# A change to a kernel

A Trainium2 kernel in Tile. Each change is traced through the code before it is run; then its result is given, and at the end why.

## The inputs

From the reference program:

~~~python
D_MODEL = 1024
BATCH = 1
SEQ = 512
DEPTH = 1
N_META = 16
BLOCK = 128
WINDOW = 128
ATTN_PAD = BLOCK - N_META
ATTN_WIDTH = D_MODEL // 2
HEAD_DIM = 64
N_Q_HEADS = ATTN_WIDTH // HEAD_DIM
N_KV_HEADS = 2
GQA = N_Q_HEADS // N_KV_HEADS
KV_WIDTH = N_KV_HEADS * HEAD_DIM
SSM_WIDTH = D_MODEL - ATTN_WIDTH
SSM_CH = 16
SSM_GROUPS = SSM_WIDTH // SSM_CH
SSM_STATE = 64
DT_MIN = 0.001
DT_MAX = 0.1
IN_WIDTH = ATTN_WIDTH + 2 * KV_WIDTH + SSM_WIDTH
PEER_HEADS = 8
PEER_N_KEYS = 128
PEER_EXPERTS = PEER_N_KEYS * PEER_N_KEYS
PEER_TOPK = 16
PEER_DK = 256
PEER_HALF = PEER_DK // 2
PEER_CHUNK = 256
NORM_EPS = 1e-6
MASK_VALUE = -1e30
DEPTH_2 = 2
MEM_LEN = 256
MLA_HEADS = 8
MLA_NOPE = 64
MLA_ROPE = 32
MLA_V = 64
MLA_Q_RANK = 384
MLA_KV_RANK = 256
ROPE_BASE = 10000.0
NSA_HEADS = 8
NSA_KV_HEADS = 2
NSA_GROUP = NSA_HEADS // NSA_KV_HEADS
NSA_DH = 64
CMP_STRIDE = 16
CMP_BLOCK = 2 * CMP_STRIDE
CMP_HIDDEN = 128
SEL_BLOCK = 64
N_SEL = 16
WINDOW_2 = 512
FORCED_SCORE = 1e4
def setup_inputs(seed=0):
    out = dict(first_inputs(seed))
    for name, value in second_inputs(seed + 1).items():
        if name != "x":
            out[name + "_2"] = value
    return out
def setup_inputs(seed=0):
    import zlib
    import numpy as np
    out = dict(_drawn_inputs(seed))
    spreads = {}
    factors = {'q_norm_g': 3.576,
     'k_norm_g': 3.127,
     'attn_sinks': 8.0,
     'ssm_a_re': 8.0,
     'ssm_glu_b': 5.518,
     'attn_out_g': 3.29,
     'ssm_out_g': 3.267,
     'norm2_g': 2.985,
     'ln_in_g_2': 2.73,
     'ln_mem_g_2': 8.0,
     'ln_mem_b_2': 5.564,
     'mla_cq_g_2': 8.0,
     'mla_ckv_g_2': 8.0,
     'nsa_pe_k_2': 8.0,
     'nsa_w1_k_2': 3.614,
     'nsa_b1_k_2': 8.0,
     'nsa_w2_k_2': 3.664,
     'nsa_pe_v_2': 8.0,
     'nsa_b1_v_2': 8.0,
     'ffn_conv_b_2': 6.519}
    for name, (base, spread) in spreads.items():
        noise = np.random.default_rng([zlib.crc32(name.encode()), seed]).standard_normal(out[name].shape)
        drawn = base * np.exp(spread * noise) if base else spread * noise
        out[name] = jnp.asarray(drawn.astype(out[name].dtype))
    for name, factor in factors.items():
        out[name] = (out[name] * factor).astype(out[name].dtype)
    return out
~~~

## The kernel

This version passes the check below. Parts that the changes do not touch are left out, as marked.

~~~python
import math
from contextlib import ExitStack
from itertools import chain
import numpy as np
import concourse.bass as bass
import concourse.bacc as bacc
import concourse.tile as tile
from concourse import mybir
from concourse.bass_utils import run_bass_kernel_spmd
F32 = mybir.dt.float32
F32R = mybir.dt.float32r
BF16 = mybir.dt.bfloat16
U32 = mybir.dt.uint32
AF = mybir.ActivationFunctionType
OP = mybir.AluOpType
AX = mybir.AxisListType
S = 512
NM = 16
L = S + NM
D = 1024
HALVES = (0, NM + S // 2), (NM + S // 2, L)
KC = D // 128
TT = S // 128
# ... lines 24 to 40 left out
def constants():
# ... lines 42 to 54 left out
    mm = np.zeros((128, 4, 2), np.float32)
# ... lines 56 to 60 left out
    dist = 384 + p[:, None] - k[None, :]
# ... lines 62 to 82 left out
def pack(i):
# ... lines 84 to 158 left out
    for n, names in PACKS.items():
        o[n] = np.concatenate([o.pop(k).reshape(128, -1) for k, _ in names], axis=1)
    return {k: np.ascontiguousarray(v) for k, v in o.items()}
class Stream:
    def __init__(self, k, ahead=2):
        self.k, self.ahead = k, ahead
        self.src, self.raw, self.got = [], {}, {}
        self.n_load = self.n_split = self.n_used = 0
        self.lo_eng = None
        self.wide = {}
    def add(self, aps, wide=(), where=None):
# ... lines 170 to 172 left out
    def _load(self, upto):
        while self.n_load < min(upto, len(self.src)):
            t = self.k.p0.tile([128, 1024], F32, tag="wraw", name="wraw", bufs=self.k.RAW)
# ... lines 176 to 178 left out
    def _split(self, upto):
        while self.n_split < min(upto, len(self.src)):
            n = self.n_split
            self._load(n + 1)
            t = self.raw.pop(n)
            if n in self.wide:
                hi, lo = self.wide[n]()
            else:
                hi = self.k.p0.tile([128, 1024], F32R, tag="whi", name="whi", bufs=self.ahead + 1)
                lo = self.k.p0.tile([128, 1024], F32R, tag="wlo", name="wlo", bufs=self.ahead + 1)
            self.k.split_sb(t, hi, lo, self.lo_eng)
            self.got[n] = (hi, lo)
            self.n_split += 1
            self._load(n + 1 + self.k.RAW)
    def next(self, held=0):
# ... lines 194 to 196 left out
        return self.got.pop(n)
class Kernel:
    RAW = 3
    LAST = 5
    NP = 10
# ... lines 202 to 208 left out
    def split_sb(self, src, hi, lo, eng=None):
        self.nc.scalar.copy(hi, src)
        (eng or self.nc.vector).tensor_tensor(lo, src, hi.bitcast(F32), op=OP.subtract)
    def mm3(self, out, l, r, start, stop):
        mm = self.nc.tensor.matmul
        mm(out, l[0], r[0], start=start, stop=False)
        mm(out, l[0], r[1], start=False, stop=False)
        mm(out, l[1], r[0], start=False, stop=stop)
    def load(self, pool, name, shape, src=None, dt=F32, eng=None, tag=None):
        t = pool.tile(shape, dt, name=name, tag=tag or name, bufs=1)
        (eng or self.nc.sync).dma_start(out=t, in_=self.a[name] if src is None else src)
        return t
    def unpack(self, pool, name, eng=None):
        names = PACKS[name]
        t = self.load(pool, name, [128, sum(w for _, w in names)], eng=eng)
# ... lines 224 to 231 left out
    def rstd(self, pool, out, ss, n, eps, tags=None, bufs=1):
        v = self.nc.vector
        shape = list(out.shape)
        w = int(np.prod(shape[1:]))
        tag = f"rs{w}"
        m, t = (pool.tile([128, w], F32, name=tag + c, tag=tags or tag + c, bufs=bufs)[:shape[0]] for c in "mt")
        if len(shape) > 2:
            m, t = (x.rearrange("p (a b) -> p a b", b=shape[2]) for x in (m, t))
        v.tensor_scalar(m, ss, 1.0 / n, eps, op0=OP.mult, op1=OP.add)
        self.nc.scalar.sqrt(t, m)
        v.reciprocal(out, t)
        v.tensor_tensor(t, out, out, op=OP.mult)
        v.tensor_tensor(t, t, m, op=OP.mult)
        v.tensor_scalar(t, t, -0.5, 1.5, op0=OP.mult, op1=OP.add)
        v.tensor_tensor(out, out, t, op=OP.mult)
    def rsqrt1(self, pool, out, x, n, eps):
        g = self.nc.gpsimd
        I32 = mybir.dt.int32
        m, t, y = (pool.tile([128, 1], F32, name="rq" + c, tag="rq" + c, bufs=2) for c in "mty")
        g.tensor_scalar(m, x, 0.5 / n, 0.5 * eps, op0=OP.mult, op1=OP.add)
        g.tensor_scalar(y.bitcast(I32), m.bitcast(I32), -0.5, float(0xdf3759df - 2 ** 32 - 2 ** 22), op0=OP.mult, op1=OP.add)
        for n in range(3):
            g.tensor_tensor(t, y, y, op=OP.mult)
            g.tensor_scalar(t, t, m, 1.5, op0=OP.mult, op1=OP.subtract)
            g.tensor_tensor(out if n == 2 else y, t, y, op=OP.mult)
    def rsqrt(self, pool, out, x, n, eps):
        v = self.nc.vector
        I32 = mybir.dt.int32
        w = out.shape[1]
        m, t, y = (pool.tile([128, 8], F32, name="rw" + c, tag="rw" + c, bufs=2)[:, :w] for c in "mty")
        v.tensor_scalar(m, x, 0.5 / n, 0.5 * eps, op0=OP.mult, op1=OP.add)
        v.tensor_scalar(y.bitcast(I32), m.bitcast(I32), -0.5, float(0xdf3759df - 2 ** 32 - 2 ** 22), op0=OP.mult, op1=OP.add)
        for n in range(3):
            v.tensor_tensor(t, y, y, op=OP.mult)
            v.tensor_tensor(t, t, m, op=OP.mult)
            v.scalar_tensor_tensor(out if n == 2 else y, t, 1.5, y, op0=OP.subtract, op1=OP.mult)
    def run(self):
        tc, nc = self.tc, self.nc
        with ExitStack() as st:
            self.p0 = st.enter_context(tc.tile_pool(name="p0", reuse_waits="tile", bufs=1))
            self.dram = st.enter_context(tc.tile_pool(name="dram", reuse_waits="tile", bufs=1, space=bass.MemoryType.DRAM))
            self.W = Stream(self)
# ... lines 274 to 277 left out
            self.psbufs = {"mm": 3, "T": 3, "o": 2}
            self.ps = st.enter_context(tc.tile_pool(name="ps2", reuse_waits="tile", bufs=1, space=bass.MemoryType.PSUM))
# ... lines 280 to 285 left out
    def consts(self):
        nc, p0 = self.nc, self.p0
# ... lines 288 to 291 left out
        got = self.unpack(p0, "pack1", nc.sync)
        self.iota = got["c_iota"]
# ... lines 294 to 300 left out
        self.p1 = got
# ... lines 302 to 306 left out
        self.ident = p0.tile([128, 128], F32, name="ident")
        nc.vector.tensor_scalar(self.ident, self.iota, self.pidx, None, op0=OP.is_equal)
    def plan(self):
        a, W = self.a, self.W
# ... lines 311 to 331 left out
    def wide_out(self):
        return tuple(self.po.tile([128, 1024], F32R, name="x" + n, tag="x" + n, bufs=self.po_wide) for n in ("hi", "lo"))
# ... lines 334 to 340 left out
    def phase_a(self):
        tc, nc = self.tc, self.nc
        with ExitStack() as st:
            self.pa = st.enter_context(tc.tile_pool(name="pa", reuse_waits="tile", bufs=1))
            self.psbufs = {"mm": 2, "pk": 2, "bu": 2, "y": 1, "oT": 1}
# ... lines 346 to 348 left out
            self.W.lo_eng = None
# ... lines 350 to 353 left out
            for need in ssm:
                have -= need
                while have < 0:
                    c = next(fill, None)
                    if c is None:
                        break
                    have += c
            for _ in fill:
                pass
            self.finish_a()
    def mmtile(self, name="mm", shape=(128, 512)):
        return self.ps.tile(list(shape), F32, tag="mm", name=name, bufs=self.psbufs["mm"])
    def norm_in(self):
# ... lines 367 to 372 left out
        xs = pa.tile([128, TT, D], F32, name="xs", tag="big16")
        g1 = self.p1["g1"]
        for b in range(2):
# ... lines 376 to 396 left out
            for k in range(0, KC, 2):
                pt = self.bank("pk", (128, 2, 256), "pt")
# ... lines 399 to 401 left out
                for j in range(2):
                    hi, lo = self.xnhi[:, k + j, o], self.xnlo[:, k + j, o]
# ... lines 404 to 407 left out
        ps = self.mmtile("pj")
# ... lines 409 to 425 left out
    def ssm_params(self):
        nc, pa = self.nc, self.pa
        v = nc.vector
        are, aim, ldt = (self.p1[n] for n in ("a_re", "a_im", "log_dt"))
# ... lines 430 to 435 left out
        v.tensor_tensor(self.mag, are, dt, op=OP.mult)
# ... lines 437 to 453 left out
        NA, NB = 22, 24
# ... lines 455 to 480 left out
        c1, s1 = self.cosS[:, :, NA + 1], self.nsinS[:, :, NA + 1]
        nr, ni, den, x1, cr, ci = (new(m) for m in ("nr", "ni", "den", "x1", "cr", "ci"))
        v.tensor_tensor(nr, self.mag, c1, op=OP.mult)
        v.tensor_scalar(nr, nr, -1.0, None, op0=OP.add)
        v.scalar_tensor_tensor(ni, self.mag, -1.0, s1, op0=OP.mult, op1=OP.mult)
        v.tensor_tensor(den, are, are, op=OP.mult)
# ... lines 487 to 489 left out
        v.tensor_tensor(cr, nr, are, op=OP.mult)
# ... lines 491 to 493 left out
        v.tensor_tensor(ci, ni, are, op=OP.mult)
# ... lines 495 to 532 left out
    def fill_pad(self, pad, src, a):
        for g2 in range(2):
            rows = slice(g2 * 64, g2 * 64 + 64)
# ... lines 536 to 538 left out
    def ssm(self):
        nc, pa = self.nc, self.pa
        v, g, pe = nc.vector, nc.gpsimd, nc.tensor
        NA, NB = self.NA, self.NB
        new = lambda n, b=2, w=L: pa.tile([128, w], F32, name=n, tag="s_" + n, bufs=b)
        live = {}
# ... lines 545 to 602 left out
        for T in range(17):
# ... lines 604 to 615 left out
    def proj_qkv(self):
# ... lines 617 to 626 left out
        for c in range(4):
# ... lines 628 to 630 left out
            sq = pa.tile([128, L], F32, name="sq", tag="sq", bufs=1)
# ... lines 632 to 638 left out
        self.kz = [pa.tile([128, L], F32, name=f"kz{g}") for g in range(2)]
# ... lines 640 to 643 left out
        for h in range(2):
            hs = slice(h * 264, h * 264 + 264)
            ps = self.proj(w, h * 264, h * 264 + 264)
            sq = pa.tile([128, L], F32, name="sq", tag="sq", bufs=1)
# ... lines 648 to 665 left out
        self.vt = pa.tile([128, TT, 128], F32, name="vt")
# ... lines 667 to 682 left out
    def attention(self):
# ... lines 684 to 689 left out
        for i in range(TT):
            qs = slice(i * 128, i * 128 + 128)
# ... lines 692 to 695 left out
            mx, nm, sm, es, rr = small("mx"), small("nm"), small("sm"), small("es"), small("rr")
# ... lines 697 to 730 left out
            for c in range(4):
                pT = self.mmtile("pT", (128, 2, 2, 128))
                PT = pa.tile([128, 2, 2, 128], F32, name="PT", bufs=2)
# ... lines 734 to 743 left out
            sq = pa.tile([128, 4, 128], F32, name="sqa", tag="sq", bufs=1)
# ... lines 745 to 755 left out
    def memory_in(self):
# ... lines 757 to 765 left out
        for t in range(2):
            self.layer_norm(pa, mem[:, t], mem[:, t], gb[:, 0], gb[:, 1], eng=nc.gpsimd)
            for q in range(2):
                pt = self.mmtile("pt", (128, 4, 128))
# ... lines 770 to 775 left out
    def memory(self):
# ... lines 777 to 781 left out
        for l in range(2):
            for n in range(16):
# ... lines 784 to 794 left out
                else:
                    pt = self.bank("pk", (128, 2, 128), "pt")
# ... lines 797 to 806 left out
    def layer_norm(self, pool, out, x, g, b, eps=1e-5, st=None, eng=None, tail=0):
# ... lines 808 to 829 left out
    def finish_a(self):
# ... lines 831 to 839 left out
        sq = pa.tile([128, 4, S], F32, name="sqz", tag="scr2")
# ... lines 841 to 908 left out
    def to_T(self, src, t, hi, lo, tag="mm"):
        nc = self.nc
        for q in range(2):
            pt = self.bank(tag, (128, 4, 128), "pt")
# ... lines 913 to 918 left out
    def lin_T(self, w, hi, lo, nk=KC, name="pl"):
        ps = self.mmtile(name)
# ... lines 921 to 935 left out
        for _ in top:
# ... lines 937 to 962 left out
    def route(self):
# ... lines 964 to 967 left out
        for t in range(TT):
# ... lines 969 to 1001 left out
            sm = pp.tile([128, 8], F32, name="sm")
# ... lines 1003 to 1048 left out
    def phase_p2(self):
# ... lines 1050 to 1063 left out
        def prep(n):
# ... lines 1065 to 1068 left out
            hi, lo = hl[:, 0], hl[:, 1]
# ... lines 1070 to 1075 left out
        for n in range(128):
# ... lines 1077 to 1082 left out
            ws.append((n, self.W.next(held=0)) + act.pop(n))
            if 128 - self.LAST <= n < 127:
                continue
            for t in range(TT):
                ts = slice(t * 128, t * 128 + 128)
                for m, w, hi, lo in ws:
                    for h in range(2):
                        hs = slice(h * 512, h * 512 + 512)
                        self.mm3(acc[t][h], (hi[:, ts], lo[:, ts]), (w[0][:, hs], w[1][:, hs]), m == 0, m == 127)
                if n == 127:
# ... lines 1093 to 1096 left out
                    if self.stop != "p":
                        self.layer_norm(pp, self.xres[:, t], self.xres[:, t], lnw[:, 0], lnw[:, 1], st=st)
                        self.to_T(self.xres[:, t], t, *self.x0, tag=("T", "o", "mm", "mm")[t])
# ... lines 1100 to 1102 left out
    def block2(self):
        tc, nc = self.tc, self.nc
        with ExitStack() as st:
            self.pb = pb = st.enter_context(tc.tile_pool(name="pb", reuse_waits="tile", bufs=1))
            dist = self.load(pb, "c_dist", [128, S + 12], eng=nc.sync)
            self.dist, self.qsc, self.slope = dist[:, :S], dist[:, S:S + 4], dist[:, S + 4:]
            mask = self.load(pb, "c_mask", [128, 128], tag="mask32", eng=nc.sync)
            self.maskb = pb.tile([128, 128], BF16, name="maskb")
            nc.vector.tensor_copy(self.maskb, mask)
            self.identb = pb.tile([128, 128], BF16, name="identb")
            nc.vector.tensor_copy(self.identb, self.ident)
            self.ones128 = pb.tile([128, 128], F32, name="ones128")
            nc.vector.memset(self.ones128, 1.0)
            X, Y = (self.p0, "T16a", self.p0, "T16b"), (pb, "T16c", pb, "T16d")
            x = self.x0
            for l in range(2):
                x = self.layer(l, x, X, Y)
                X, Y = Y, X
# ... lines 1121 to 1133 left out
    def bank(self, tag, shape=(128, 512), name=None):
        return self.ps.tile(list(shape), F32, tag=tag, name=name or tag, bufs=self.psbufs[tag])
    def pair(self, where, n=KC, name="xT"):
        pa, ta, pb, tb = where
        return (pa.tile([128, n, S], F32R, name=name + "hi", tag=ta),
                pb.tile([128, n, S], F32R, name=name + "lo", tag=tb))
    def xpair(self, where, name="xT"):
        pa, ta, pb, tb = where
        return (pa.tile([128, 2, KC, S // 2], F32R, name=name + "hi", tag=ta),
                pb.tile([128, 2, KC, S // 2], F32R, name=name + "lo", tag=tb))
# ... lines 1144 to 1148 left out
    def split_ps(self, ps, hi, lo):
        self.nc.scalar.copy(hi, ps)
        self.nc.vector.tensor_tensor(lo, ps, hi.bitcast(F32), op=OP.subtract)
    def out_ln(self, act, nk, lnw, x, last=False, spill=False):
# ... lines 1153 to 1155 left out
        held = self.po_ring + self.po_wide
        stats = {}
        for h in range(2):
            acc = [self.bank(("T" if h else "mm") if t < 3 else "o") for t in range(TT)]
# ... lines 1160 to 1170 left out
            if h:
                self.W.lo_eng = self.nc.gpsimd
            ws = [self.W.next(held=max(0, j - self.po_wide)) for j in range(nkp - first)]
            for t in range(TT):
                for j, w in enumerate(ws):
# ... lines 1176 to 1179 left out
                if h:
                    xr = self.xres[:, t]
                    self.layer_norm(self.po, xr, xr, lnw[:, 0], lnw[:, 1], st=stats[t], tail=512 if last and t == TT - 1 else 0)
                    if not last:
                        self.to_T(xr, t, *x)
                    if spill:
                        self.nc.gpsimd.dma_start(out=self.xdram[:, t], in_=xr)
    def layer(self, l, x, X, Y):
        nc, pb = self.nc, self.pb
        with ExitStack() as st:
            self.pl = st.enter_context(self.tc.tile_pool(name=f"pl{l}", reuse_waits="tile", bufs=1))
            with self.scratch():
# ... lines 1192 to 1197 stand in the diff
                self.mla(l, mix)
        ch = lambda x: [[x[p][:, k] for k in range(KC)] for p in range(2)]
        with self.scratch():
            self.po_wide, self.po_ring = 4, 0
            x1 = self.xpair(Y)
            self.out_ln([m[4:] + m[:4] for m in ch(mix)], KC, self.ln_load(f"ln1{l}"), x1)
        self.dump(f"x{l}a", self.xres)
        with ExitStack() as st:
            self.pl = st.enter_context(self.tc.tile_pool(name=f"px{l}", reuse_waits="tile", bufs=1))
# ... lines 1207 to 1214 left out
        with ExitStack() as st:
            self.pl = st.enter_context(self.tc.tile_pool(name=f"pf{l}", reuse_waits="tile", bufs=1))
            with self.scratch():
# ... lines 1218 to 1220 left out
                self.out_ln(hid, 22, self.ln_load(f"ln3{l}"), x3, last=l == 1, spill=l == 0)
        self.dump(f"x{l + 1}", self.xres)
        return x3
    def lin_x(self, hi, lo, head=3, tags=("T", "T", "o")):
        if head:
            ws = [self.W.next(held=j) for j in range(head)]
            ps = [self.bank(tags[n]) for n in range(len(ws))]
            for h in range(2):
                hs = slice(h * 256, h * 256 + 256)
                for w, p in zip(ws, ps):
                    for k in range(KC):
                        ks = slice(k * 128, (k + 1) * 128)
                        self.mm3(p[:, hs], (w[0][:, ks], w[1][:, ks]), (hi[:, h, k], lo[:, h, k]), k == 0, k == KC - 1)
            self.W.lo_eng = None
            yield from ps
        while True:
            yield self.lin_T(self.W.next(), hi, lo)
    def lin2(self, w, hi, lo, nk=KC, off=0, tag="mm"):
        ps = self.bank(tag)
        for k in range(nk):
            ks = slice(off + k * 128, off + (k + 1) * 128)
            self.mm3(ps, (w[0][:, ks], w[1][:, ks]), (hi[:, k], lo[:, k]), k == 0, k == nk - 1)
        return ps
    def proj2(self, l, x, Y):
        nc, pb, pl = self.nc, self.pb, self.pl
        v, pe, act = nc.vector, nc.tensor, nc.scalar
        hi, lo = x
        xw = self.lin_x(hi, lo, tags=("o", "o", "T") if l == 0 else ("T", "T", "o"))
        lin = lambda: next(xw)
        ld = lambda n, s, **k: self.load(pl, f"{n}{l}", s, eng=nc.sync, **k)
        gains = [ld("cq_g", [128, 3]), ld("ckv_g", [128, 2])]
        cqv = Y[2].tile([128, 2, 4, S], F32R, name="cqv", tag=Y[3])
        cq = cqv[:, :, :3]
        ckv = pl.tile([128, 2, 2, S], F32R, name="ckv")
        self.cq, self.ckv = cq, ckv
        rows = []
        for c, g, n in ((cq, gains[0], 3), (ckv, gains[1], 2)):
            sums = self.bank("o", name="sums")
            for i in range(n):
                ps = lin()
                act.activation(c[:, 0, i], ps, AF.Copy, scale=g[:, i:i + 1])
                v.scalar_tensor_tensor(c[:, 1, i], ps, g[:, i:i + 1], c[:, 0, i].bitcast(F32), op0=OP.mult, op1=OP.subtract)
                sq = pl.tile([128, S], F32, name="sq", tag="P", bufs=self.NP)
                act.activation(sq, ps, AF.Square)
                pe.matmul(sums, self.ones128, sq, start=(i == 0), stop=(i == n - 1))
            r = pl.tile([128, S], F32, name=f"rbc{n}")
            self.rstd(pl, r, sums, 128 * n, 1e-6, tags="P", bufs=self.NP)
            rows.append(r)
        rope = pl.tile([128, S], F32, name="rope", tag="P", bufs=self.NP)
        nc.sync.dma_start(out=rope, in_=self.a["c_rope"])
        self.tq = rows[0]
        v.tensor_tensor(self.tq, self.tq, rope, op=OP.mult)
        self.rkv = rows[1]
        pt = self.bank("T", (128, TT, 128))
        for t in range(TT):
            pe.transpose(pt[:, t], self.rkv[:, t * 128:t * 128 + 128], self.ident)
        self.rkc = pl.tile([128, TT], F32, name="rkc")
        v.tensor_copy(self.rkc, pt[:, :, 0])
        ps = lin()
        kr = pl.tile([128, S], F32, name="kr", tag="P", bufs=self.NP)
        t = pl.tile([128, S], F32, name="krt", tag="P", bufs=self.NP)
# ... lines 1282 to 1284 left out
        sg = pl.tile([32, S], F32, name="sg", tag="P", bufs=self.NP)
        act.activation(sg, ps[:32], AF.Sigmoid)
        pt = self.bank("T", (128, TT, 32))
        for t in range(TT):
            pe.transpose(pt[:, t], sg[:, t * 128:t * 128 + 128], self.ident[:32, :32])
        self.gate = pl.tile([128, TT, 32], F32, name="gate")
        v.tensor_copy(self.gate, pt)
        Z = Y[0].tile([128, 2, 2, S + 1], F32, name="Z", tag=Y[1])
        pe_, b1, w2, w1 = {}, {}, {}, {}
        for i, n in enumerate("kv"):
            ps = lin()
            for e in range(2):
                for g in range(2):
                    (act.copy if g else v.tensor_copy)(Z[e * 64:e * 64 + 64, i, g, :S - e], ps[g * 64:g * 64 + 64, e:])
            pe_[n], b1[n], w2[n] = ld(f"pe_{n}", [128, 16]), ld(f"b1_{n}", [128, 1]), ld(f"w2_{n}", [128, 64])
            w1[n] = ld(f"w1_{n}", [128, 16, 128], tag="vt" if n == "k" else "kz")
        hid = []
        for i, n in enumerate("kv"):
            zz = pl.tile([128, 16, 2, 31], F32, name="zz", tag="ptc", bufs=1)
# ... lines 1304 to 1306 left out
            ph = self.bank("T", (128, 2, 31))
# ... lines 1308 to 1312 left out
            hid.append(h)
        self.kT = Y[0].tile([128, 8, S], F32, name="kT", tag=Y[1])
        for h in range(8):
            nc.gpsimd.tensor_copy(self.kT[64:96, h], kr[64:96])
        self.kcb = pl.tile([128, 64], F32, name="kcb")
        nc.gpsimd.memset(self.kcb, 0.0)
        pk = self.bank("T", (128, 64))
        for g in range(2):
            gs = slice(g * 64, g * 64 + 64)
            pe.matmul(pk[gs, g * 32:g * 32 + 32], w2["k"], hid[0][:, g], start=True, stop=True)
            act.copy(self.kcb[gs, g * 32:g * 32 + 32], pk[gs, g * 32:g * 32 + 32])
        vcs = pl.tile([128, 2, 128], F32R, name="vcs")
        nc.gpsimd.memset(vcs.bitcast(F32), 0.0)
        pv = self.bank("T", (128, 64))
        for e in range(2):
            for g in range(2):
                r = slice(32 * (2 * e + g), 32 * (2 * e + g) + 32)
                pe.matmul(pv[r], hid[1][:, g], w2["v"], start=True, stop=True)
                act.copy(vcs[r, g, :64], pv[r])
                v.tensor_tensor(vcs[r, g, 64:], pv[r], vcs[r, g, :64].bitcast(F32), op=OP.subtract)
        self.vcs = vcs
        self.q2 = self.p0.tile([128, 8, S], F32R, name="q2", tag="xres")
        self.pcs = pl.tile([128, 4, S], F32R, name="pcs", tag="ptc")
# ... lines 1336 to 1339 left out
        for c in range(4):
            ps = lin()
            q = pl.tile([128, S], F32, name="q", tag="P", bufs=self.NP)
            act.activation(q, ps, AF.Copy, scale=self.qsc[:, c:c + 1])
            for g in range(2):
                r = slice(g * 64, g * 64 + 64)
                hi = self.q2[:64, 4 * g + c]
                act.copy(hi, q[r])
                v.scalar_tensor_tensor(self.q2[64:, 4 * g + c], ps[r], -0.125 * 2.0 ** (4 * g + c + 1), hi.bitcast(F32),
                                       op0=OP.mult, op1=OP.subtract)
            ps = self.bank("T", (128, TT, 64))
# ... lines 1351 to 1356 left out
            mx, sm = (pl.tile([128, TT, 2], F32, name=m, tag=m, bufs=2) for m in ("cmx", "csm"))
            v.tensor_reduce(mx, s, axis=AX.X, op=OP.min)
            v.tensor_tensor(s, s, mx[:, :, :, None].to_broadcast(sh), op=OP.subtract)
            act.activation(s, s, AF.Exp, scale=-1.0)
            v.tensor_tensor(s, s, cm[:, :, None, :].to_broadcast(sh), op=OP.mult)
            v.tensor_reduce(sm, s, axis=AX.X, op=OP.add)
            v.tensor_scalar(sm, sm, 1e-30, None, op0=OP.max)
            v.reciprocal(sm, sm)
            v.tensor_tensor(sm, sm, gate[:, :, c, :, 0], op=OP.mult)
            nc.gpsimd.tensor_tensor(s, s, sm[:, :, :, None].to_broadcast(sh), op=OP.mult)
            sc.append(s)
        self.k2 = pl.tile([128, 2, 2, 2, S], F32R, name="k2", tag="kz")
        for b in range(2):
            ps = lin()
            for g in range(2):
                r = slice(g * 64, g * 64 + 64)
                for e in range(2):
                    o = slice(e * 64, e * 64 + 64)
                    hi = self.k2[o, b, g, 0]
                    act.copy(hi, ps[r])
                    v.tensor_tensor(self.k2[o, b, g, 1], ps[r], hi.bitcast(F32), op=OP.subtract)
        v1 = pl.tile([128, 2, S], F32R, name="v1")
        self.v2 = [[x.rearrange("p (t e d) -> p t e d", t=TT, e=2) for x in y]
                   for y in ((cqv[:, 0, 3], cqv[:, 1, 3]), (v1[:, 0], v1[:, 1]))]
        for b in range(2):
            ps = lin()
            vT = pl.tile([128, S], F32, name="vT", tag="P", bufs=self.NP)
            act.copy(vT, ps)
            pt = self.bank("T", (128, TT, 128))
            for t in range(TT):
                pe.transpose(pt[:, t], vT[:, t * 128:t * 128 + 128], self.ident)
            for g in range(2):
                x = self.v2[b][g]
                ds = slice(g * 64, g * 64 + 64)
                act.copy(x[:, :, 0], pt[:, :, ds])
                v.tensor_tensor(x[:, :, 1], pt[:, :, ds], x[:, :, 0].bitcast(F32), op=OP.subtract)
        for c, s in enumerate(sc):
            pt = self.bank("T", (64, TT, 128))
            for i in range(TT):
                pe.transpose(pt[:, i], s[:, i].rearrange("p g n -> p (g n)"), self.ident)
            pt = pt.rearrange("p t q -> p (t q)")
            act.copy(self.pcs[:64, c], pt)
            v.tensor_tensor(self.pcs[64:, c], pt, self.pcs[:64, c].bitcast(F32), op=OP.subtract)
    def softmax(self, rows, scale, gates=None, mx=None):
# ... lines 1401 to 1409 stand in the diff
        for j, (s, p) in enumerate(rows):
            nc.scalar.activation(p, s, AF.Exp, bias=mx[:, j:j + 1], scale=scale, accum_out=sm[:, j:j + 1])
        v.reciprocal(sm[:, :n], sm[:, :n])
        for j, (s, p) in enumerate(rows):
            if gates is not None:
                nc.gpsimd.tensor_scalar(p, p, sm[:, j:j + 1], gates[j], op0=OP.mult, op1=OP.mult)
            else:
                nc.gpsimd.tensor_scalar(p, p, sm[:, j:j + 1], 1.0, op0=OP.mult, op1=OP.mult)
    def turn(self, p, n):
        nc = self.nc
        pt = self.bank("T", (128, TT, 128))
        for j in range(n):
            nc.tensor.transpose(pt[:, j], p[:, j * 128:j * 128 + 128], self.ident)
        out = self.PT[:, self.turns % 4]
        self.turns += 1
        (nc.scalar.copy if self.turns % 2 else nc.vector.tensor_copy)(out[:, :n], pt[:, :n])
        return out
    def nsa(self, l, mix, fill):
        nc, pl = self.nc, self.pl
        v, pe = nc.vector, nc.tensor
        gate = self.gate[:, :, :24].rearrange("p t (g c b) -> p t c g b", g=2, b=3)
        hl = [[m[:, k].rearrange("p (j e q) -> p j e q", j=2, e=2) for m in mix] for k in range(4)]
        turns = 0
        def scores(i, g, hp):
            n = 128 * (i + 1)
# ... lines 1435 to 1451 stand in the diff
        def values(i, g, hp, ps, o):
            nonlocal turns
            blocks = [(b, j) for b in range(2) for j in range(i + 1)]
            for m in range(0, len(blocks), 2):
                pt = self.bank("T", (128, 2, 2, 128))
                for x, (b, j) in enumerate(blocks[m:m + 2]):
                    for e in range(2):
                        pe.transpose(pt[:, x, e], ps[2 * b + e][:, j * 128:j * 128 + 128], self.ident)
                hi, lo = hl[turns % 4]
                turns += 1
                self.split_ps(pt, hi, lo)
                for x, (b, j) in enumerate(blocks[m:m + 2]):
                    lhs = self.v2[b][g][:, j].rearrange("p e d -> p (e d)")
# ... lines 1465 to 1475 stand in the diff
            values(i, g, hp, got.pop(n), o)
            if n >= 2:
                next(fill, None)
            if hp == 1:
                r = slice(g * 64, g * 64 + 64)
                if g == 0:
                    t, sm = (pl.tile([128, 4, 128], F32, name=m, tag="P", bufs=self.NP) for m in ("ot", "os"))
                nc.scalar.copy(t[r], o[64:])
                v.tensor_tensor(sm[r], o[:64], t[r], op=OP.add)
                if g == 1:
                    self.split_sb(sm, mix[0][:, 4:, qs], mix[1][:, 4:, qs], nc.gpsimd)
        for _ in fill:
            pass
    def mla_kv(self, Y):
        nc, pl = self.nc, self.pl
        v, act = nc.vector, nc.scalar
        w = self.W.next()
        vt = pl.tile([128, TT, S], F32, name="vt", tag="vt", bufs=1)
        for t in range(TT):
            ts = slice(t * 128, t * 128 + 128)
            ps = self.bank("mm")
# ... lines 1497 to 1499 left out
            act.activation(vt[:, t], ps, AF.Copy, scale=self.rkc[:, t:t + 1])
            yield
        self.vt = vt
        w = self.W.next()
        for c in range(4):
            ps = self.lin2(w, self.ckv[:, 0], self.ckv[:, 1], 2, off=c * 256)
            for e in range(2):
                r = slice(e * 64, e * 64 + 64)
                v.tensor_tensor(self.kT[:64, 2 * c + e], ps[r], self.rkv[r], op=OP.mult)
            yield
    def mla_q(self, upto):
        nc, pl = self.nc, self.pl
# ... lines 1512 to 1515 left out
        while self.q_next < upto:
            h = self.q_next
            self.q_next += 1
            ps = self.bank("mm")
# ... lines 1520 to 1526 left out
            q = self.qring[:96, h % 4]
            t = pl.tile([128, S], F32, name="qt", tag="P", bufs=self.NP)
            v.tensor_tensor(q, ps[:96], self.tq[:96], op=OP.mult)
            v.tensor_tensor(t[64:96], ps[96:], self.tq[96:], op=OP.mult)
            nc.gpsimd.tensor_tensor(q[64:96], q[64:96], t[64:96], op=OP.add)
            self.q_got[h] = q
            yield
    def mla(self, l, mix):
# ... lines 1535 to 1579 stand in the diff
        mk, mv = (pl.tile([128, 2, 2 * D], F32R, name=n) for n in ("mk", "mv"))
        for m, src in ((mk, self.mkd[l].rearrange("p n s -> p (n s)")), (mv, self.mvd[l].rearrange("p t d -> p (t d)"))):
            nc.gpsimd.dma_start(out=m[:, 1].bitcast(F32), in_=src)
            self.split_sb(m[:, 1].bitcast(F32), m[:, 0], m[:, 1])
        mk = mk.rearrange("p e (n s) -> p e n s", n=KC)
        mv = mv.rearrange("p e (t d) -> p e t d", t=2)
        xw = self.lin_x(*x)
        for n in range(KC):
            self.split_ps(next(xw), xo[0][:, n], xo[1][:, n])
        def scores(h, m):
            rows = []
            ps = self.bank("mm", (128, 2, 256))
            for e in range(2):
                qs = slice((2 * m + e) * 128, (2 * m + e) * 128 + 128)
                for k in range(2):
                    n = 2 * h + k
                    self.mm3(ps[:, e], (xo[0][:, n, qs], xo[1][:, n, qs]), (mk[:, 0, n], mk[:, 1, n]), k == 0, k == 1)
                p = pl.tile([128, 256], F32, name="P", tag="P", bufs=self.NP)
                rows.append((ps[:, e], p))
            self.softmax(rows, 1.0 / 16)
            return [r[1] for r in rows]
        units = [(h, m) for h in range(4) for m in range(2)]
        got = {n: scores(*units[n]) for n in range(2)}
        for n, (h, m) in enumerate(units):
            if n + 2 < len(units):
                got[n + 2] = scores(*units[n + 2])
            P = got.pop(n)
            if m == 0:
                PT = pl.tile([128, 2, 2, S], F32R, name="PT", bufs=2)
            pt = self.bank("T", (128, 2, 2, 128))
            for e in range(2):
                for b in range(2):
                    pe.transpose(pt[:, b, e], P[e][:, b * 128:b * 128 + 128], self.ident)
            ms = slice(m * 256, m * 256 + 256)
            self.split_ps(pt.rearrange("p b e q -> p b (e q)"), PT[:, 0, :, ms], PT[:, 1, :, ms])
            if m == 1:
                for k in range(2):
                    o = self.bank("o")
                    d = slice((2 * h + k) * 128, (2 * h + k) * 128 + 128)
                    for b in range(2):
                        self.mm3(o, (mv[:, 0, b, d], mv[:, 1, b, d]), (PT[:, 0, b], PT[:, 1, b]), b == 0, b == 1)
                    self.split_ps(o, xo[0][:, 2 * h + k], xo[1][:, 2 * h + k])
    def ffn_up(self, l, x, X):
        nc, pl = self.nc, self.pl
# ... lines 1624 to 1630 left out
        for c in range(22):
            ts = []
            for j in range(2):
# ... lines 1634 to 1639 left out
                ts.append(t)
            act.activation(ts[1], ts[1], AF.Silu)
            nc.gpsimd.tensor_tensor(ts[0], ts[0], ts[1], op=OP.mult)
            self.split_sb(ts[0], hid[0][c], hid[1][c])
# ... lines 1644 to 1656 left out
~~~

## The check

Each version is built for the chip and then run in the instruction-level simulator with its race detector on. The run must end, and the outputs must be finite and agree with the reference within bounds. A version can fail by a data race, a semaphore race, a deadlock, NaN or inf, wrong values, a read of memory that it has not written, or a refusal by the build. The simulator fills memory that was never written with NaN and refuses most reads of bytes that still belong to an earlier tile. Tile gives a tile its slot at its first write; tiles of one tag take their slots in the order in which the code first writes them, while other ready work may be reordered; a deadlock over slots is found when the kernel is built.

## Change 1, to the kernel above

~~~diff
--- before.py
+++ after.py
@@ -1192,6 +1192,7 @@
                 self.proj2(l, x, Y)
             with self.scratch():
                 mix = self.pair(X, name="mix")
+                self.W.lo_eng = nc.gpsimd
                 kv = self.mla_kv(Y)
                 self.q_ws, self.q_next, self.q_got = {}, 0, {}
                 self.nsa(l, mix, chain(kv, self.mla_q(4)))
@@ -1401,9 +1402,9 @@
         nc, pl = self.nc, self.pl
         v = nc.vector
         n = len(rows)
-        sm = pl.tile([128, 4], F32, name="sm", tag="sm", bufs=3)
+        sm = pl.tile([128, 4], F32, name="sm", tag="sm", bufs=4)
         if mx is None:
-            mx = pl.tile([128, 4], F32, name="mx", tag="mx", bufs=3)
+            mx = pl.tile([128, 4], F32, name="mx", tag="mx", bufs=4)
             for j, (s, p) in enumerate(rows):
                 v.tensor_reduce(mx[:, j:j + 1], s, axis=AX.X, op=OP.max)
             v.tensor_scalar(mx[:, :n], mx[:, :n], -scale, None, op0=OP.mult)
@@ -1435,17 +1436,21 @@
             w = max(n, 256)
             qs = slice(i * 128, i * 128 + 128)
             rows, gs = [], []
-            mx = pl.tile([128, 4], F32, name="mx", tag="mx", bufs=3)
+            mx = pl.tile([128, 4], F32, name="mx", tag="mx", bufs=4)
             for b in range(2):
                 for c in (2 * hp, 2 * hp + 1):
                     j = len(rows)
-                    ps = self.bank("mm")
+                    if j % (512 // w) == 0:
+                        bank = self.bank("mm")
+                    ps = bank[:, j % (512 // w) * w:]
                     for e in range(2):
                         pe.matmul(ps[:, :w], self.q2[:, 4 * g + c, qs], self.k2[:, b, g, e, :w], start=e == 0, stop=e == 1)
-                    p = pl.tile([128, S], F32, name="P", tag="P", bufs=self.NP)
-                    v.tensor_tensor_reduce(p[:, :n], ps[:, :n], self.dist[:, S - n:], 2.0 ** -(4 * g + c + 1.0), 3.0e38,
+                    if j * n % 512 == 0 or n > 256:
+                        P = pl.tile([128, S], F32, name="P", tag="P", bufs=self.NP)
+                    p = P[:, j * n % 512 if n <= 256 else 0:][:, :n]
+                    v.tensor_tensor_reduce(p, ps[:, :n], self.dist[:, S - n:], 2.0 ** -(4 * g + c + 1.0), 3.0e38,
                                            op0=OP.add, op1=OP.min, accum_out=mx[:, j:j + 1])
-                    rows.append((p[:, :n], p[:, :n]))
+                    rows.append((p, p))
                     gs.append(gate[:, i, c, g, b + 1:b + 2])
             self.softmax(rows, -1.0, gs, mx)
             return [r[1] for r in rows]
@@ -1465,11 +1470,14 @@
                     for r in (hi, lo):
                         pe.matmul(o[:, 2 * hp:2 * hp + 2], lhs, r[:, x], start=False, stop=(hp == 1 and m + 2 >= len(blocks) and x == 1 and r is lo))
         units = [(i, g, hp) for i in range(TT) for g in range(2) for hp in range(2)]
-        got = {0: scores(*units[0])}
+        got = {}
         for n, (i, g, hp) in enumerate(units):
             qs = slice(i * 128, i * 128 + 128)
-            if n + 1 < len(units):
-                got[n + 1] = scores(*units[n + 1])
+            while len(got) < (4, 3, 2, 2)[i] and n + len(got) < len(units):
+                m = n + len(got)
+                if len(got) > 1 and units[m][0] > 1:
+                    break
+                got[m] = scores(*units[m])
             if hp == 0:
                 o = self.bank("o", (128, 4, 128))
                 pe.matmul(o, self.vcs[:, g], self.pcs[:, :, qs], start=True, stop=False)
@@ -1535,45 +1543,72 @@
         nc, pl = self.nc, self.pl
         v, pe, act = nc.vector, nc.tensor, nc.scalar
         scale = 96 ** -0.5
-        vt, kT = self.vt, self.kT
+        kT = self.kT
         self.xres = self.p0.tile([128, TT, D], F32, name="xres")
         nc.gpsimd.dma_start(out=self.xres, in_=self.xdram)
-        self.PT = pl.tile([128, 4, TT, 128], F32, name="PT", tag="ptc", bufs=1)
-        self.turns = 0
-        def scores(c, i, q):
-            n = 128 * (i + 1)
-            qs = slice(i * 128, i * 128 + 128)
+        v2 = pl.tile([128, TT, 8, 2, 64], F32R, name="v2m", tag="kz")
+        for t in range(TT):
+            x = self.vt[:, t].rearrange("p (h d) -> p h d", h=8)
+            act.copy(v2[:, t, :, 0], x)
+            v.tensor_tensor(v2[:, t, :, 1], x, v2[:, t, :, 0].bitcast(F32), op=OP.subtract)
+        diag = pl.tile([128, 2, 2, 512], F32R, name="PTd", tag="ptc")
+        nc.gpsimd.memset(diag[:, :, :, :128].bitcast(F32), 0.0)
+        full = pl.tile([128, 2, 2, 512], F32R, name="PTf", tag="vt")
+        def scores(c, m, q):
             rows = []
             for e in range(2):
-                ps = self.bank("mm")
-                pe.matmul(ps[:, :n], q[e][:, qs], kT[:96, 2 * c + e, :n], start=True, stop=False)
-                pe.matmul(ps[:, n - 128:n], self.identb, self.maskb, start=False, stop=True)
-                p = pl.tile([128, S], F32, name="P", tag="P", bufs=self.NP)
-                rows.append((ps[:, :n], p[:, :n]))
+                for a in range(2):
+                    i = 2 * m + a
+                    n = 128 * (i + 1)
+                    if m or not a:
+                        bank = self.bank("mm")
+                        P = pl.tile([128, S], F32, name="P", tag="P", bufs=self.NP)
+                    o = 0 if m or not a else 128
+                    ps = bank[:, o:o + n]
+                    pe.matmul(ps, q[e][:, i * 128:i * 128 + 128], kT[:96, 2 * c + e, :n], start=True, stop=False)
+                    pe.matmul(ps[:, n - 128:], self.identb, self.maskb, start=False, stop=True)
+                    rows.append((ps, P[:, o:o + n]))
             self.softmax(rows, scale)
             return [r[1] for r in rows]
-        def values(c, i, ps, o):
-            qs = slice(i * 128, i * 128 + 128)
-            pts = [self.turn(p, i + 1) for p in ps]
-            for j in range(i + 1):
-                for e in range(2):
-                    d = slice((2 * c + e) * 64, (2 * c + e) * 64 + 64)
-                    pe.matmul(o[e * 64:e * 64 + 64, qs], vt[:, j, d], pts[e][:, j], start=(j == 0), stop=(j == i))
-        units = [(c, i) for c in range(4) for i in range(TT)]
+        turns = 0
+        def values(c, m, ps, o):
+            nonlocal turns
+            for e in range(2):
+                for jp in range(m + 1):
+                    pt = self.bank("T", (128, 2, 2, 128))
+                    for x in range(2):
+                        for a in range(2):
+                            if 2 * jp + x <= 2 * m + a:
+                                pe.transpose(pt[:, 1 - x, a], ps[2 * e + a][:, (2 * jp + x) * 128:(2 * jp + x) * 128 + 128], self.ident)
+                    hi, lo = ((diag if jp == m else full)[:, e, p] for p in range(2))
+                    z = slice(128 if jp == m else 0, 512)
+                    self.split_ps(pt.rearrange("p x a q -> p (x a q)")[:, z], hi[:, z], lo[:, z])
+                    for x in range(2):
+                        j = 2 * jp + x
+                        lhs = v2[:, j, 2 * c + e].rearrange("p e d -> p (e d)")
+                        xs = slice((1 - x) * 256, (1 - x) * 256 + 256)
+                        for r in (hi, lo):
+                            pe.matmul(o[e][:, m * 256:m * 256 + 256], lhs, r[:, xs], start=(j == 0 and r is hi), stop=(j == 2 * m + 1 and r is lo))
+        units = [(c, m) for c in range(4) for m in range(2)]
         q = lambda c: [self.q_got[2 * c], self.q_got[2 * c + 1]]
         fill = self.mla_q(8)
-        got = {n: scores(*units[n], q(units[n][0])) for n in range(2)}
-        for n, (c, i) in enumerate(units):
-            if i % 2 == 0 and c in (1, 2):
+        got = {}
+        for n, (c, m) in enumerate(units):
+            if 1 <= n <= 4:
                 next(fill, None)
-            if n + 2 < len(units):
-                c1, i1 = units[n + 2]
-                got[n + 2] = scores(c1, i1, q(c1))
-            if i == 0:
-                o = self.bank("o")
-            values(c, i, got.pop(n), o)
-            if i == TT - 1:
-                self.split_ps(o, mix[0][:, c], mix[1][:, c])
+            for k in range(n, min(n + (2 if m else 3), len(units))):
+                if k not in got:
+                    got[k] = scores(*units[k], q(units[k][0]))
+            if m == 0:
+                o = [self.bank("o") for _ in range(2)]
+            values(c, m, got[n], o)
+            if m == 1:
+                t, sm = (pl.tile([128, S], F32, name=x, tag="P", bufs=self.NP) for x in ("ot", "os"))
+                for e in range(2):
+                    r = slice(e * 64, e * 64 + 64)
+                    act.copy(t[r], o[e][64:])
+                    v.tensor_tensor(sm[r], o[e][:64], t[r], op=OP.add)
+                self.split_sb(sm, mix[0][:, c], mix[1][:, c], nc.gpsimd)
     def cross(self, l, x, xo):
         nc, pl = self.nc, self.pl
         v, pe = nc.vector, nc.tensor
~~~

### Trace

1. The diff, in order.
   - `layer`: `W.lo_eng` becomes GpSimd before `mla_kv`.
   - `softmax`: tags `sm` and `mx` go from 3 to 4 slots.
   - `nsa.scores`: `mx` 4 slots; two score rows share an `mm` bank when `w` is 256; rows share a `P` tile when `n <= 256`.
   - `nsa` units: a variable look-ahead of up to 4 units.
   - `mla`: new tiles `v2m` (tag `kz`), `PTd` (tag `ptc`) and `PTf` (tag `vt`); scores per pair of query tiles, giving four rows; `values` with transposes into `T` banks and F32R matmuls into two `o` banks; the halves added through `ot` and `os` (tag `P`).

2. `lo_eng`. The lo half becomes `tensor_tensor(lo, src, hi.bitcast(F32))` on GpSimd. `src`, `hi` and `lo` are `p0` or `po` tiles in SBUF, so no PSUM operand reaches GpSimd. This closes.

3. `nsa.scores` indexing.
   - i=0: n=128, w=256, `512 // w` is 2, so banks are taken at j=0 and j=2, at offsets 0 and 256. `P` is taken at j=0 only, at offsets 0, 128, 256, 384.
   - i=1: n=256, banks as before; `j * n % 512` is 0, 256, 0, 256, so two `P` tiles.
   - i=2: w=384, `512 // w` is 1, so four banks and four `P` tiles; i=3 is the same with 512 columns.
   - Does `start` of the second half of a bank damage the first? The Trainium skill's PSUM page says that the first matmul of a group clears bits and not data, and the first half's group has already ended at e=1. The data stay intact.

4. Do the banks suffice in `nsa` at i=2, with four rows and `"mm": 3`? Each bank is read by `tensor_tensor_reduce`, which writes `p` in SBUF and one column of `mx`. The row appended is `(p, p)`, so softmax never reads the bank again. Row 0's bank is therefore free before row 3 needs it.

5. `P` slots in `nsa`, `NP = 10`.
   - n=0: units 0..3, one tile each, 4 live.
   - n=3: units 3,4,5,6 hold 1+2+2+2 = 7, and `ot`/`os` from n=1 make 9.
   - n=6: m=8 breaks the loop, because `len(got) > 1`.
   - n=7: unit 7 (2), unit 8 (4), `ot`/`os` (2) give 8.
   - n=10 and n=11: 4+4+2 = 10. The `qt` tile of the fill comes after `values` has popped one unit, so it has tiles to wait for that do finish.
   - n=15: 4 plus 2.
   
   The count stays at 10 or below.

6. New `mla` tiles.
   - `v2m` is 4·8·2·64·4 = 16384 bytes; `k2` under `kz` is 2·2·2·512·4 = 16384.
   - `PTd` is 2·2·512·4 = 8192, the same as `pcs` under `ptc`.
   - `PTf` is 8192, the same as `vt`.
   
   The last reads of `k2` and `pcs` are in `nsa`; the last reads of `vt` are the four trips that fill `v2`, before `PTf` is first written at m=1. No cycle arises from these tags.

7. `values` contents. For jp=m, x=0 transposes a=0 and a=1 into `pt[:, 1]`; x=1 transposes only a=1 into `pt[:, 0, 1]`. `pt[:, 0, 0]` is never written, but `z` is 128:512, so it is not read. The matching columns 0:128 of `diag` are zeroed once for both e and both p. For m=1, jp=0, all four blocks are written and `z` is 0:512. The matmul slices are x=0 → 256:512 and x=1 → 0:256, which agrees with the `1 - x` placement. `start` falls on j=0 with hi, `stop` on j=2m+1 with lo, and the m=1 start clears bits after the m=0 columns are complete. The values close.

8. `mla.scores`, m=0. `if m or not a` takes a bank at a=0 only; a=1 goes to columns 128:384. That is two banks for four rows, one for each e, and two `P` tiles. With three `mm` slots this can proceed.

9. `mla.scores`, m=1. The condition is true for every (e, a), so `bank = self.bank("mm")` runs four times: n=384, 512, 384, 512. The rows are `(ps, P[:, o:o + n])`, where `ps` is the PSUM bank itself. How many slots has `mm`? `self.psbufs = {"mm": 3, "T": 3, "o": 2}` goes with the pool `ps2`. It sums to 8 banks, all that PSUM has, and `out_ln` relies on three `mm` or `T` banks for `t < 3`. So there are three slots for four banks.

10. Can a bank be freed midway? `softmax(rows, scale)` is called with `mx=None`. Its hunk plus the printed remainder gives the whole body:
    - `v.tensor_reduce(mx[:, j:j + 1], s, ...)` for j=0..3, reading each bank;
    - `v.tensor_scalar(mx[:, :n], mx[:, :n], -scale, ...)` with n=4, which needs all four columns;
    - `nc.scalar.activation(p, s, AF.Exp, bias=mx[:, j:j + 1], ...)`, which reads each bank again.
    
    The chain: row 3's matmul needs an `mm` slot. Slots are held by rows 0, 1 and 2, and row 0's is released only after its Exp. That Exp needs the scaled `mx`, which needs the reduce of row 3, which reads the bank that row 3's matmul has yet to write. The cycle is closed.

11. Does reordering avoid it? Tiles of one tag are first written in code order, so row 3 is fourth after rows 0 to 2, and older `mm` tiles can at best leave all three slots free. Three are still too few. The fourth `mx` slot does not help; the shortage is in banks. The earlier form had two rows per call and used two banks. The cycle is met at unit (c=0, m=1), in the first trip n=0, whose look-ahead covers k=0..2.

12. Remaining places. The `ot`/`os` sum reads one PSUM operand, `o[e][:64]`, beside SBUF `t[r]`, which is legal. `split_sb` there uses GpSimd on SBUF only. `o` takes both of its two slots per c and both are read out at m=1, so the next pair can follow. The fill gives heads 4..7 at n=1..4, while `q(2)` is first needed at k=4, reached at n=2 through its look-ahead, after heads 4 and 5. These close.

13. Weighing: the only fault found is the four-bank softmax against three `mm` slots. It holds on every schedule and appears while slots are assigned, before any value is computed. The forecast is a deadlock found at build.

Verdict before the run: it deadlocks (chance of passing: 3 in 100).

### Result

The version deadlocked.

~~~text
DeadlockException: Deadlock detected!
Tile whi_19426 (needed by I-19428, InstTensorCopy from kernel.py::210) is waiting for a slot of tag 'whi' (without tag= or offset=, a tile's tag is its name) of pool 'p0' (bufs=3); all of that tag's slots are held by whi_18098, whi_18399, whi_19001.
Tile wraw_19430 (needed by I-19431, InstDMACopy from kernel.py::176) is waiting for a slot of tag 'wraw' (without tag= or offset=, a tile's tag is its name) of pool 'p0' (bufs=3); all of that tag's slots are held by wraw_18102, wraw_18403, wraw_19005.
Tile mm_18863 (needed by I-18865, InstMatmult from kernel.py::1568) is waiting for a slot of tag 'mm' (without tag= or offset=, a tile's tag is its name) of pool 'ps2' (bufs=3); all of that tag's slots are held by mm_18851, mm_18855, mm_18859.
If the tiles on a line above must be live at the same time, raise bufs= for their tag or give some of them another tag.
  line 1688, in kernel: with tile.TileContext(nc, schedule_with_timeline_sim=True) as tc:
~~~

## Trying a fix

Steps 9 and 10 found it: `mm_18863` is the fourth score bank, and `mm_18851`, `mm_18855` and `mm_18859` hold all three `ps2` slots; `whi` and `wraw` likely queue behind. Each softmax must cover only one `e`, two banks; PSUM has no ninth bank to give.

~~~diff
--- before.py
+++ after.py
@@ -1569,5 +1569,5 @@
                     pe.matmul(ps[:, n - 128:], self.identb, self.maskb, start=False, stop=True)
                     rows.append((ps, P[:, o:o + n]))
-            self.softmax(rows, scale)
+                self.softmax(rows[2 * e:], scale)
             return [r[1] for r in rows]
         turns = 0
~~~

At m=1 one `e` needs two of three banks, and its Exp instructions release them without anything from the next `e`. Row order for `values` is unchanged. There are now two `mx` and `sm` tiles per unit, but each is finished inside its own call, so four slots suffice. `P` peaks at 2+4+2 for the look-ahead, below ten. The remaining risk is a second fault behind the deadlock. Chance of passing: 86 in 100.

The patched version passed the check.

The pass confirms the cause and runs the rest of the change, though not on a chip. The patch cures the fault and keeps the change except the one four-row softmax. It also splits the m=0 call, whose two banks already fitted. "Each softmax must cover only one `e`" is too strong: three rows fit three banks, and rows moved to SBUF first, as in `nsa.scores`, would also do. That `whi` and `wraw` queue behind stays a likely reading.

## Why change 1 failed

The deciding rule is Tile's, and the message agrees with it: a slot is freed only after its tile's last access, and tiles of one tag are first written in code order. Before the change, a softmax call in `mla` covered two rows in two banks. In `nsa.scores`, `tensor_tensor_reduce` moves each row to `P`, and `rows.append((p, p))` leaves no later bank read.

On a chip. The build stops while the instructions are being ordered, so no program exists and nothing reaches a chip.

The trace in hindsight. The forecast was right. Steps 9 and 10 decided it, and step 11 placed it. Recounted: the `nsa` tag `P` peaks at 4+4+2 = 10 at n=10, `v2m` is 16384 bytes like `k2`, and heads 4 and 5 exist before k=4 is scored at n=2. The trace made no `P` count for `mla`: at n=2 the look-ahead holds 2+4+2 = 8 tiles, `ot`/`os` can add 2 and the fill's `qt` 1, which makes 11 against an `NP` of 10, but `ot`/`os` and `qt` finish without the later tiles; the "below ten" of the try holds for the look-ahead alone. The first run settled the bank doubt. The patched version ran the diagonal zero block, the `o` groups, the `ot`/`os` sum and the `nsa` sharing and look-ahead, and passed with them together.

To carry over. When a change makes one softmax call cover more rows, count the PSUM tiles that are read again after a step needing all rows, and compare that count with the `bufs` of their tag. Rows already moved to SBUF before that step do not count.
